# mLSTM chunk step: order of the intra-chunk product and the state update on the tensor, vector and scalar engines

A Trainium2 kernel in raw Bass, reviewed for correctness before it was run.

## The reference

~~~python
import math
import jax, jax.numpy as jnp
from jax import lax
import numpy as np
D_MODEL = 1024
BATCH = 1
SEQ = 1024
DEPTH = 1
M_HEADS = 4
M_QK_DIM = 128
M_V_DIM = 256
M_QK = M_HEADS * M_QK_DIM
M_WIDTH = M_HEADS * M_V_DIM
M_CHUNK = 64
CONV_WIDTH = 4
A_HEADS = 8
A_HEAD_DIM = 64
A_V_DIM = 2 * A_HEAD_DIM
A_QK = A_HEADS * 2 * A_HEAD_DIM
A_WIDTH = A_HEADS * A_V_DIM
Q_BLOCK = 128
ROPE_THETA = 500000.0
ROPE_DIMS = A_HEAD_DIM // 4
EPS = 1e-6
SPLIT_SIZES = (2 * M_QK, M_WIDTH, 4 * M_HEADS, M_WIDTH, M_WIDTH, A_QK, A_QK, A_WIDTH, A_WIDTH, 2 * D_MODEL)
IN_COLS = sum(SPLIT_SIZES)
kernel_name = "hybrid_mlstm_diffattn_gated_block"
def _rmsnorm(x, g):
    xf = x.astype(jnp.float32)
    y = xf * lax.rsqrt(jnp.mean(xf * xf, axis=-1, keepdims=True) + EPS)
    return (y * g.astype(jnp.float32)).astype(x.dtype)
def _rope_partial(x):
    S = x.shape[-2]
    half = ROPE_DIMS // 2
    inv = ROPE_THETA ** (-jnp.arange(0, ROPE_DIMS, 2, dtype=jnp.float32) / ROPE_DIMS)
    ang = jnp.arange(S, dtype=jnp.float32)[:, None] * inv[None, :]
    cos, sin = jnp.cos(ang), jnp.sin(ang)
    xf = x.astype(jnp.float32)
    x1, x2, rest = xf[..., :half], xf[..., half:ROPE_DIMS], xf[..., ROPE_DIMS:]
    out = jnp.concatenate([x1 * cos - x2 * sin, x2 * cos + x1 * sin, rest], axis=-1)
    return out.astype(x.dtype)
def _centred_dwconv(x, w, b):
    C = x.shape[-1]
    left = CONV_WIDTH // 2
    y = lax.conv_general_dilated(x, w[:, None, :].astype(x.dtype), window_strides=(1,),
                                 padding=[(left, CONV_WIDTH - 1 - left)],
                                 dimension_numbers=('NWC', 'WIO', 'NWC'), feature_group_count=C)
    return y + b.astype(x.dtype)
def _mlstm_chunkwise(q, k, v, i_pre, log_f):
    N, H, S, dk = q.shape
    dv = v.shape[-1]
    L = M_CHUNK
    nc = S // L
    f32 = jnp.float32
    q = q.astype(f32) * (dk ** -0.5)
    def chunk(t):
        return jnp.moveaxis(t.astype(f32).reshape(t.shape[:2] + (nc, L) + t.shape[3:]), 2, 0)
    qc, kc, vc, ic = chunk(q), chunk(k), chunk(v), chunk(i_pre)
    ac = jnp.cumsum(chunk(log_f), axis=-1)
    causal = jnp.tril(jnp.ones((L, L), dtype=bool))
    def body(carry, xs):
        C, n, m = carry
        qb, kb, vb, ib, ab = xs
        D = ab[..., :, None] - ab[..., None, :] + ib[..., None, :]
        D = jnp.where(causal, D, -jnp.inf)
        inter = ab + m[..., None]
        mj = jnp.maximum(inter, jnp.max(D, axis=-1))
        w_inter = jnp.exp(inter - mj)
        s = jnp.einsum('nhjd,nhsd->nhjs', qb, kb) * jnp.exp(D - mj[..., None])
        num = w_inter[..., None] * jnp.einsum('nhjd,nhde->nhje', qb, C) + jnp.einsum('nhjs,nhse->nhje', s, vb)
        den = w_inter * jnp.einsum('nhjd,nhd->nhj', qb, n) + jnp.sum(s, axis=-1)
        h = num / jnp.maximum(jnp.abs(den), jnp.exp(-mj))[..., None]
        A = ab[..., -1]
        g = A[..., None] - ab + ib
        m_new = jnp.maximum(A + m, jnp.max(g, axis=-1))
        wk = jnp.exp(g - m_new[..., None])
        decay = jnp.exp(A + m - m_new)
        C_new = decay[..., None, None] * C + jnp.einsum('nhs,nhsd,nhse->nhde', wk, kb, vb)
        n_new = decay[..., None] * n + jnp.einsum('nhs,nhsd->nhd', wk, kb)
        return (C_new, n_new, m_new), h
    init = (jnp.zeros((N, H, dk, dv), f32), jnp.zeros((N, H, dk), f32), jnp.zeros((N, H), f32))
    _, hs = lax.scan(body, init, (qc, kc, vc, ic, ac))
    return jnp.moveaxis(hs, 0, 2).reshape(N, H, S, dv)
def _diff_attention(q, k, v, lam):
    B, H, _, S, dh = q.shape
    nb = S // Q_BLOCK
    scale = dh ** -0.5
    qb = jnp.moveaxis(q.reshape(B, H, 2, nb, Q_BLOCK, dh), 3, 0)
    def block(qblk):
        s = jnp.einsum('bhcqd,bhckd->bhcqk', qblk, k).astype(jnp.float32) * scale
        p = jax.nn.softmax(s, axis=-1)
        a = p[:, :, 0] - lam * p[:, :, 1]
        return jnp.einsum('bhqk,bhke->bhqe', a, v.astype(jnp.float32))
    out = lax.map(block, qb)
    return jnp.moveaxis(out, 0, 2).reshape(B, H, S, 2 * dh).astype(v.dtype)
def _layer(x, layer_idx, pre_g, w_in, conv_w, conv_b, gate_b, m_norm_g, lambda_qk, a_norm_g,
           w_branch_m, w_branch_a, b_merge, w_out, post_g):
    B, S, _ = x.shape
    xn = _rmsnorm(x, pre_g)
    proj = xn @ w_in
    cuts = [int(c) for c in np.cumsum(SPLIT_SIZES)[:-1]]
    m_qk, m_v, m_g, m_o, m_z, a_q, a_k, a_v, a_z, g_merge = jnp.split(proj, cuts, axis=-1)
    m_qk = jax.nn.silu(_centred_dwconv(m_qk, conv_w, conv_b))
    mq, mk = jnp.split(m_qk, 2, axis=-1)
    mq = mq.reshape(B, S, M_HEADS, M_QK_DIM).transpose(0, 2, 1, 3)
    mk = mk.reshape(B, S, M_HEADS, M_QK_DIM).transpose(0, 2, 1, 3)
    mv = m_v.reshape(B, S, M_HEADS, M_V_DIM).transpose(0, 2, 1, 3)
    gates = (m_g.reshape(B, S, 4, M_HEADS) + gate_b).astype(jnp.float32).transpose(2, 0, 3, 1)
    i_fw, f_fw, i_bw, f_bw = gates[0], gates[1], gates[2], gates[3]
    q2 = jnp.concatenate([mq, jnp.flip(mq, 2)], axis=0)
    k2 = jnp.concatenate([mk, jnp.flip(mk, 2)], axis=0)
    v2 = jnp.concatenate([mv, jnp.flip(mv, 2)], axis=0)
    i2 = jnp.concatenate([i_fw, jnp.flip(i_bw, -1)], axis=0)
    lf2 = jax.nn.log_sigmoid(jnp.concatenate([f_fw, jnp.flip(f_bw, -1)], axis=0))
    h2 = _mlstm_chunkwise(q2, k2, v2, i2, lf2)
    h = h2[:B] + jnp.flip(h2[B:], 2)
    h = _rmsnorm(h.transpose(0, 2, 1, 3), m_norm_g.reshape(M_HEADS, M_V_DIM)).astype(x.dtype)
    h_a = jax.nn.sigmoid(m_o) * h.reshape(B, S, M_WIDTH) * jax.nn.silu(m_z)
    aq = _rope_partial(a_q.reshape(B, S, A_HEADS, 2, A_HEAD_DIM).transpose(0, 2, 3, 1, 4))
    ak = _rope_partial(a_k.reshape(B, S, A_HEADS, 2, A_HEAD_DIM).transpose(0, 2, 3, 1, 4))
    av = a_v.reshape(B, S, A_HEADS, A_V_DIM).transpose(0, 2, 1, 3)
    lam_init = 0.8 - 0.6 * math.exp(-0.3 * layer_idx)
    lq = lambda_qk.astype(jnp.float32)
    lam = jnp.exp(jnp.sum(lq[0] * lq[1])) - jnp.exp(jnp.sum(lq[2] * lq[3])) + lam_init
    o = _diff_attention(aq, ak, av, lam)
    o = _rmsnorm(o, a_norm_g).astype(jnp.float32) * (1.0 - lam_init)
    o = o.astype(x.dtype).transpose(0, 2, 1, 3).reshape(B, S, A_WIDTH)
    h_b = o * jax.nn.silu(a_z)
    g = jax.nn.sigmoid(g_merge + b_merge)
    g_a, g_b = jnp.split(g, 2, axis=-1)
    y = g_a * (h_a @ w_branch_m) + g_b * (h_b @ w_branch_a)
    out = y @ w_out
    return x + _rmsnorm(out, post_g)
def setup_inputs(seed: int = 0) -> dict:
    key = jax.random.key(seed)
    ks = jax.random.split(key, 16)
    f32 = jnp.float32
    nrm = lambda k, shp, s: (jax.random.normal(k, shp, f32) * s)
    x = nrm(ks[0], (BATCH, SEQ, D_MODEL), 1.0)
    pre_norm_g = 1.0 + nrm(ks[1], (DEPTH, D_MODEL), 0.02)
    w_in = nrm(ks[2], (DEPTH, D_MODEL, IN_COLS), D_MODEL ** -0.5)
    conv_w = nrm(ks[3], (DEPTH, CONV_WIDTH, 2 * M_QK), CONV_WIDTH ** -0.5)
    conv_b = nrm(ks[4], (DEPTH, 2 * M_QK), 0.02)
    f_base = jnp.linspace(3.0, 6.0, M_HEADS, dtype=f32)
    zero = jnp.zeros((M_HEADS,), f32)
    gate_base = jnp.stack([zero, f_base, zero, f_base])[None]
    gate_b = gate_base + nrm(ks[5], (DEPTH, 4, M_HEADS), 0.1)
    m_norm_g = 1.0 + nrm(ks[6], (DEPTH, M_WIDTH), 0.02)
    lambda_qk = nrm(ks[7], (DEPTH, 4, A_HEAD_DIM), 0.1)
    a_norm_g = 1.0 + nrm(ks[8], (DEPTH, A_V_DIM), 0.02)
    w_branch_m = nrm(ks[9], (DEPTH, M_WIDTH, D_MODEL), M_WIDTH ** -0.5)
    w_branch_a = nrm(ks[10], (DEPTH, A_WIDTH, D_MODEL), A_WIDTH ** -0.5)
    b_merge = nrm(ks[11], (DEPTH, 2 * D_MODEL), 0.02)
    w_out = nrm(ks[12], (DEPTH, D_MODEL, D_MODEL), D_MODEL ** -0.5)
    post_norm_g = 1.0 + nrm(ks[13], (DEPTH, D_MODEL), 0.02)
    return {"x": x, "pre_norm_g": pre_norm_g, "w_in": w_in, "conv_w": conv_w, "conv_b": conv_b,
            "gate_b": gate_b, "m_norm_g": m_norm_g, "lambda_qk": lambda_qk, "a_norm_g": a_norm_g,
            "w_branch_m": w_branch_m, "w_branch_a": w_branch_a, "b_merge": b_merge, "w_out": w_out,
            "post_norm_g": post_norm_g}
def reference(x, pre_norm_g, w_in, conv_w, conv_b, gate_b, m_norm_g, lambda_qk, a_norm_g,
              w_branch_m, w_branch_a, b_merge, w_out, post_norm_g):
    for l in range(DEPTH):
        x = _layer(x, l, pre_norm_g[l], w_in[l], conv_w[l], conv_b[l], gate_b[l], m_norm_g[l],
                   lambda_qk[l], a_norm_g[l], w_branch_m[l], w_branch_a[l], b_merge[l], w_out[l],
                   post_norm_g[l])
    return x
_drawn_inputs = setup_inputs
def setup_inputs(seed=0):
    import zlib
    import numpy as np
    out = dict(_drawn_inputs(seed))
    spreads = {}
    factors = {'conv_b': 7.969, 'm_norm_g': 7.125, 'a_norm_g': 4.69, 'b_merge': 8.0, 'post_norm_g': 3.88}
    for name, (base, spread) in spreads.items():
        noise = np.random.default_rng([zlib.crc32(name.encode()), seed]).standard_normal(out[name].shape)
        drawn = base * np.exp(spread * noise) if base else spread * noise
        out[name] = __import__('jax').numpy.asarray(drawn.astype(out[name].dtype))
    for name, factor in factors.items():
        out[name] = (out[name] * factor).astype(out[name].dtype)
    return out
~~~

## The kernel before

This version passed the check below.

Parts that the change does not touch are left out, as marked.

~~~python
import math
from contextlib import ExitStack
import numpy as np
import concourse.bass as bass
from concourse import mybir
P = 128
D = 1024
S = 1024
KT = D // P
ST = S // P
HALF = 512
MH, MQK, MV = 4, 128, 256
NC = S // P
AH, AD, AV = 8, 64, 128
CONV = 4
THETA, ROPE = 500000.0, AD // 4
EPS = 1e-6
LAM_INIT = 0.8 - 0.6 * math.exp(-0.3 * 0)
MASKED = -1e30
LARGEST = 80.0
SPLITS = (2 * MH * MQK, MH * MV, 4 * MH, MH * MV, MH * MV, 2 * AH * AD, 2 * AH * AD, AH * AV, AH * AV, 2 * D)
C_MQK, C_MV, C_MG, C_MO, C_MZ, C_AQ, C_AK, C_AV, C_AZ, C_GM, IN_COLS = (
    int(c) for c in np.cumsum((0,) + SPLITS))
G_M = 8
G_A = G_M + 8 * MH
G_GL = G_A + 4 * (AH - 1)
G_G = G_GL + 4
G_FA = G_G + 8
G_FB = G_FA + KT
G_O = G_FB + KT
G_END = G_O + KT
F32 = mybir.dt.float32
F32R = mybir.dt.float32r
ALU = mybir.AluOpType
ACT = mybir.ActivationFunctionType
AX_X = mybir.AxisListType.X
PASSES = ((0, 0), (0, 1), (1, 0))
QUARTER = 2 * P
QUARTERS = D // QUARTER
AHEAD = 6
SPLIT_K = 2
K_ID, K_REV, K_MASK, K_COS, K_SIN = 0, P, 2 * P, 4 * P, 4 * P + S
K_END = 4 * P + 2 * S
Q_B, Q_WINTER, Q_EMJ, Q_WK = range(4)
Q_ALL = 4
ROWS = 32 + MH
V_CW, V_CB, V_MG = 0, CONV * 2 * MH, (CONV + 1) * 2 * MH
V_BM, V_AG, V_ROWS = V_MG + KT, V_MG + 3 * KT, V_MG + 3 * KT + 1
PREP_DVE = ("wg_zero", "wg_hi", "wg_lo", "vecs", "conv0", "again", "bmerge", "pick",
# ... lines 50 to 52 left out
PREP_ACT = ("lam_exp", "exp_f", "ln_f", "decay", "w_inter", "emj", "w_k")
N_SMALL = 13
# ... lines 55 to 64 left out
V_ROUND = (0, 3)
# ... lines 66 to 70 left out
def hybrid_block(nc, x, pre_norm_g, w_in, conv_w, conv_b, gate_b, m_norm_g, lambda_qk, a_norm_g,
                 w_branch_m, w_branch_a, b_merge, w_out, post_norm_g, consts, out):
    ctx = ExitStack()
    with ctx:
        def sb(name, shape, dt=F32, at=ctx):
            return at.enter_context(nc.sbuf_tensor(name, shape, dt))
        def sem(name):
            return ctx.enter_context(nc.semaphore(name))
        def signal(name, per_head=1, base=0):
            return Signal(sem(name), per_head, base)
        spill_m = nc.dram_tensor("spill_m", [KT, P, S], F32, kind="Internal").ap()
        spill_a = nc.dram_tensor("spill_a", [KT, P, S], F32, kind="Internal").ap()
        m_rows = nc.dram_tensor("m_rows", [2, MH, S], F32, kind="Internal").ap()
        spill_g = nc.dram_tensor("spill_g", [2 * KT, P, S], F32, kind="Internal").ap()
# ... lines 85 to 148 left out
        kseq = sb("k_seq", [P, NC, P], at=m_scope)
        vS = sb("v_split", [P, 2, NC, MV + 2], F32R, at=m_scope)
        ab = sb("sigmoid_work", [P, 2, S], at=m_scope)
        zg = sb("gate_z", [P, 2, S], at=m_scope)
        hacc = sb("h_sum", [P, NC, MV], at=m_scope)
        wt = sb("w_exp", [P, 2, P], at=m_scope)
        pt = sb("pt_split", [P, 2, 2, P], F32R, at=m_scope)
        kw = sb("kw_split", [P, 2, 2, P], F32R, at=m_scope)
        num = sb("num", [P, 2, MV + 2], at=m_scope)
        cf = sb("state_f32", [P, 2, MV + 2], at=m_scope)
        cs = sb("state_split", [P, 2, 2, MV + 2], F32R, at=m_scope)
        sc = sb("scores", [P, NC // 2, 2, P], at=m_scope)
        dsm = sb("den", [P, 3, 2], at=m_scope)
        hc = sb("head_cols", [P, 16, Q_ALL], at=m_scope)
# ... lines 163 to 201 left out
        ps = ctx.enter_context(nc.psum_tensor("ps", [P, 8, HALF], F32))
# ... lines 203 to 239 left out
        score_done = signal("score_done", 4)
        score_kept = signal("score_kept", 4)
        w_done = signal("w_done", 8)
        ptf_done = signal("ptf_done", 8)
        pthi_done = signal("pthi_done", 8)
        ptlo_done = signal("ptlo_done", 8)
        kwhi_done = signal("kwhi_done", 7)
        kwlo_done = signal("kwlo_done", 7)
        inter_done = signal("inter_done", 7)
        intra_done = signal("intra_done", 8)
        upd_done = signal("upd_done", 7)
        intersc_done = signal("intersc_done", 7)
        num_done = signal("num_done", 8)
        den_chain = signal("den_chain", 24)
# ... lines 254 to 455 left out
        def _(pool):
            def split_weights(base, per_head, h, j):
# ... lines 458 to 469 left out
                for k in range(0, KT, SPLIT_K):
                    ks_ = slice(k, k + SPLIT_K)
                    lo = pool.tensor_tensor(wsp[b][:, 1, ks_], raw[b][:, ks_], wsp[b][:, 0, ks_].bitcast(F32),
                                            ALU.subtract)
                lo.then_inc(w_low, 1)
            def rope(hh, n):
# ... lines 476 to 502 left out
            def w_arguments(h):
                pool.wait_ge(w_arg_loaded, 32 * h + 32)
                for r in range(2):
                    for c in range(0, NC, 2):
                        at = w_arg[:, r, c * P:(c + 2) * P].rearrange("p (c j) -> p c j", c=2)
                        w = pool.tensor_tensor(at, masks_f[:, r].unsqueeze(1).to_broadcast([P, 2, P]), at, ALU.subtract)
                w.then_inc(w_arg_set, 1)
            w_arguments(0)
# ... lines 511 to 527 left out
            def split_out(n, j):
# ... lines 529 to 541 left out
                for k in range(0, KT, SPLIT_K):
                    ks_ = slice(k, k + SPLIT_K)
                    lo = pool.tensor_tensor(wo[n % 2][:, 1, ks_, cols], raw[b][:, ks_],
                                            wo[n % 2][:, 0, ks_, cols].bitcast(F32), ALU.subtract)
                lo.then_inc(w_low, 1)
            for n in range(QUARTERS):
# ... lines 548 to 550 left out
        def _(pe):
            def proj_half(base, per_head, h, j, half, moving=xs, amid=None, amid_at=KT // 2, begin=0, end=KT):
# ... lines 553 to 564 left out
                if end == KT:
                    mm.then_inc(proj_done, 1)
            def product(dst, st, mv, start=True, stop=True):
                for n, (a, b) in enumerate(PASSES):
                    mm = pe.matmul(dst, st(a), mv(b), start=(start and n == 0), stop=(stop and n == 2))
# ... lines 570 to 643 left out
            def v_rounds(h, e, first=False):
                g, _ = tile_no(G_M, 8, h, 6 + e)
                pe.wait_ge(proj_read, 2 * g + 2)
                for i in range(2):
                    tr_round(h, 4 + 4 * e + i, [vz[:, e, c * P:(c + 1) * P] for c in range(4 * i, 4 * i + 4)], first)
            def chunk(r, t):
                return t if r == 0 else NC - 1 - t
            def m_scores(h, t):
                if t == 0:
                    pe.wait_ge(qk_lo.sem, qk_lo.after(h, 1))
                    pe.wait_ge(tr_read.sem, tr_read.after(h - 1, 9))
                else:
                    pe.wait_ge(score_kept.sem, score_kept.after(h, t - 1))
                for r in range(2):
                    c = chunk(r, t)
                    sl = slice(c * P, (c + 1) * P)
                    mm = product(ps[:, 2, r * P:(r + 1) * P], lambda a: kT[:, a, sl], lambda b: qT[:, b, sl])
                mm.then_inc(score_done.sem, 1)
            def n_updates(h):
                pe.wait_ge(hcols.sem, hcols.after(h, 0))
                for c in range(NC):
                    at = MV + 4 + 2 * c
                    pe.matmul(ps[:, 7, at:at + 2], kseq[:, c], hc[:, c:16 - c:15 - 2 * c, Q_WK], start=True, stop=True)
            def m_products(h, t):
                if t > 0:
                    pe.wait_ge(clo_done.sem, clo_done.after(h, t - 1))
                    pe.wait_ge(num_done.sem, num_done.after(h, t - 1))
                    for r in range(2):
                        c = chunk(r, t)
                        sl = slice(c * P, (c + 1) * P)
                        mm = product(ps[:, (5, 3)[r], 0:MV + 2], lambda a: qT[:, a, sl], lambda b: cs[:, b, r, :])
                    mm.then_inc(inter_done.sem, 1)
                pe.wait_ge(ptlo_done.sem, ptlo_done.after(h, t))
                for r in range(2):
                    c = chunk(r, t)
                    mm = product(ps[:, (4, 7)[r], 0:MV + 2], lambda a: pt[:, a, r, :], lambda b: vS[:, b, c, :])
                mm.then_inc(intra_done.sem, 1)
                if t < NC - 1:
                    pe.wait_ge(kwlo_done.sem, kwlo_done.after(h, t))
                    if t > 0:
                        pe.wait_ge(state_done.sem, state_done.after(h, t - 1))
                    for r in range(2):
                        c = chunk(r, t)
                        mm = product(ps[:, 6, r * MV:(r + 1) * MV], lambda a: kw[:, a, r, :],
                                     lambda b: vS[:, b, c, 0:MV])
                    mm.then_inc(upd_done.sem, 1)
            def h_rounds(h, e):
                for i in range(2):
                    tr_round(h, 2 * e + i, [hacc[:, c, e * P:(e + 1) * P] for c in range(4 * i, 4 * i + 4)],
                             first=(e == 0))
            def m_head(h, last):
                proj_half(G_M, 8, h, 0, 0, amid=lambda: v_rounds(h - 1, 1))
                m_scores(h, 0)
                n_updates(h)
                for t in range(NC):
                    proj_half(G_M, 8, h, (t + 1) // 2, (t + 1) % 2)
                    m_products(h, t)
                    if t + 1 < NC // 2:
                        m_scores(h, t + 1)
                proj_half(G_M, 8, h, 4, 1)
                proj_half(G_M, 8, h, 5, 0)
                pe.wait_ge(num_done.sem, num_done.after(h, NC - 1))
                pe.wait_ge(hs_done.sem, hs_done.after(h))
                h_rounds(h, 0)
                proj_half(G_M, 8, h, 5, 1)
                h_rounds(h, 1)
                for half in range(2):
                    proj_half(G_M, 8, h, 6, half)
                proj_half(G_M, 8, h, 7, 0, amid=None if last else lambda: v_rounds(h, 0), amid_at=5)
                proj_half(G_M, 8, h, 7, 1, amid=None if last else lambda: k_rounds(h), amid_at=7)
            pe.wait_ge(prep_dve, prep_dve_at("col_bw"))
            proj_half(0, 0, 0, 7, 0, amid=lambda: v_rounds(-1, 0, first=True))
            proj_half(0, 0, 0, 7, 1, amid=lambda: k_rounds(-1))
            with pe.Fori(0, MH - 1) as h:
                m_head(h, False)
            m_head(MH - 1, True)
            def a_scores(h, q):
# ... lines 721 to 743 left out
            def pv(h, n):
# ... lines 745 to 749 left out
                for k in range(KT):
                    mm = product(ps[:, 7, 0:2 * P], lambda a: va[:, a, k, :], lambda b: at_s[:, b, k, :],
                                 start=(k == 0), stop=(k == KT - 1))
                mm.then_inc(a_pv.sem, 1)
# ... lines 754 to 756 left out
            def a_head(h, first, last):
# ... lines 758 to 772 left out
                for q in range(ST):
# ... lines 774 to 781 left out
                    if q < 5:
                        filler(q + 1, amid=(lambda: v_round(1)) if q == 0 else None)
                    elif q == 5:
                        filler(6, end=4)
# ... lines 786 to 833 left out
        def _(dve):
# ... lines 835 to 844 left out
            def x_low(t):
                for i in range(2):
                    dve.wait_ge(x_hi, 2 * t + i + 1)
                    dst = slice(4 * i, 4 * i + 4), slice(t * P, (t + 1) * P)
                    dve.tensor_tensor(xs[:, 1, dst[0], dst[1]],
                                      ps[:, 2 + 2 * (t % 2) + i, :].rearrange("p (k s) -> p k s", k=4),
                                      xs[:, 0, dst[0], dst[1]].bitcast(F32), ALU.subtract).then_inc(x_lo, 1)
            def wg_cols(part):
                return wgs[:, part].rearrange("p k (kind r x) -> p k r kind x", kind=2, r=2)[:, :, :, :, 0:MH]
            wg_v = wg[:].rearrange("p k (r kind m) -> p k r kind m", r=2, kind=2)
            def split_gate_weights():
# ... lines 856 to 862 left out
                for r in range(2):
                    for kind in range(2):
                        w = dve.tensor_tensor(wg_cols(1)[:, :, r, kind], wg_v[:, :, r, kind],
                                              wg_cols(0)[:, :, r, kind].bitcast(F32), ALU.subtract)
                mark(w, "wg_lo")
            dve.wait_ge(gain_done, 1)
# ... lines 869 to 926 left out
            def qk_low(hn, j):
                dve.wait_ge(qk_hi.sem, qk_hi.after(hn, j))
                dve.tensor_tensor((qT, kT)[j][:, 1], qkf[:, j], (qT, kT)[j][:, 0].bitcast(F32),
                                  ALU.subtract).then_inc(qk_lo.sem, 1)
            def v_low(hn, e):
                for i in range(2):
                    dve.wait_ge(tr_hi.sem, tr_hi.after(hn, 2 * e + i))
                    dve.tensor_tensor(vS[:, 1, 4 * i:4 * i + 4, e * P:(e + 1) * P],
                                      ps[:, (7, 2)[i], :].rearrange("p (c d) -> p c d", c=4),
                                      vS[:, 0, 4 * i:4 * i + 4, e * P:(e + 1) * P].bitcast(F32),
                                      ALU.subtract).then_inc(tr_read.sem, 1)
            dve.wait_ge(rows_set, 7)
            gate_rows(r_i, 0, ("i_fw", "i_bw"))
# ... lines 940 to 942 left out
            dve.wait_ge(prep_act, prep_act_at("ln_f"))
            mark(dve.scalar_tensor_tensor(r_f[:], r_f[:], 0.0, r_t[:], ALU.min, ALU.subtract), "log_f")
            after_step("log_f")
            mark(dve.tensor_tensor_scan(r_t[:], r_reset[:], r_f[:], 0.0, ALU.mult, ALU.add), "a")
            after_step("a")
            mark(dve.tensor_tensor(r_i[:], r_i[:], r_t[:], ALU.subtract), "b")
            mark(dve.tensor_copy(chunks(r_carry)[:, 1:NC, 0], chunks(r_t)[:, 0:NC - 1, P - 1]), "carry")
            after_step("carry")
# ... lines 951 to 954 left out
            after_step("m_prev")
            mark(dve.tensor_tensor(r_dec[:], r_mp[:], m_end, ALU.subtract), "decay")
            wide = [ROWS, NC, P]
            mark(dve.tensor_tensor(chunks(r_winter), r_mp[:].unsqueeze(2).to_broadcast(wide), chunks(r_m),
                                   ALU.subtract), "w_inter")
            mark(dve.tensor_tensor(r_t[:], r_t[:], r_m[:], ALU.add), "a_plus_m")
            mark(dve.tensor_tensor(chunks(r_wk), chunks(r_i), m_end.unsqueeze(2).to_broadcast(wide),
                                   ALU.subtract), "w_k")
            mark(dve.tensor_copy(r_reset[32:32 + MH], r_m[32:32 + MH, ::-1]), "m_rev")
            conv_taps(0, 0)
# ... lines 965 to 968 left out
            mark(dve.scalar_tensor_tensor(neglam[:], lams[:, 3:4], -LAM_INIT, lams[:, 2:3], ALU.add,
                                          ALU.subtract), "neglam")
            conv_final(0, 0)
            dve.wait_ge(prep_pe, 4)
# ... lines 973 to 981 left out
            ones_cols = ones[:, 0:2 * NC].rearrange("p (c two) -> p c two", two=2)
            dve.tensor_copy(vS[:, 0, :, MV:MV + 2], ones_cols)
            dve.tensor_scalar(vS[:, 1, :, MV:MV + 2], ones_cols, 0.0, None, ALU.mult)
            conv_final(0, 1)
            qk_low(0, 0)
            qk_low(0, 1)
            v_low(0, 1)
            def gate_clamp(h, e, part):
                g, _ = tile_no(G_M, 8, h, 2 * e + part)
                dve.wait_ge(proj_read, 2 * g + 2)
                src = rawb[:] if part == 0 else zg[:, e]
                if part == 0 and e == 1:
                    dve.wait_ge(gate_dve.sem, gate_dve.after(h, 2))
                dve.tensor_scalar(ab[:, part], src, -1.0, LARGEST, ALU.mult, ALU.min).then_inc(gate_dve.sem, 1)
            def gate_sum(h, e):
                dve.wait_ge(gate_act.sem, gate_act.after(h, 5 * e + 3))
                dve.tensor_tensor(ab[:, 1], ab[:, 0], ab[:, 1], ALU.add).then_inc(gate_dve.sem, 1)
            def gate_final(h, e):
                dve.wait_ge(gate_act.sem, gate_act.after(h, 5 * e + 4))
                dve.scalar_tensor_tensor(zg[:, e], zg[:, e], hg[:, e:e + 1], ab[:, 1], ALU.mult,
                                         ALU.mult).then_inc(gate_dve.sem, 1)
            def chunk(r, t):
                return t if r == 0 else NC - 1 - t
            def m_step(h, t):
                dve.wait_ge(w_done.sem, w_done.after(h, t))
                if t < NC // 2:
                    dve.wait_ge(score_done.sem, score_done.after(h, t))
                    scores = ps[:, 2, 0:2 * P].rearrange("p (r j) -> p r j", r=2)
                else:
                    dve.wait_ge(score_kept.sem, score_kept.after(h, NC - 1 - t))
                    scores = sc[:, NC - 1 - t, ::-1]
                dve.tensor_tensor(wt[:], scores, wt[:], ALU.mult).then_inc(ptf_done.sem, 1)
                dve.wait_ge(pthi_done.sem, pthi_done.after(h, t))
                dve.tensor_tensor(pt[:, 1], wt[:], pt[:, 0].bitcast(F32), ALU.subtract).then_inc(ptlo_done.sem, 1)
                if t < NC - 1:
                    dve.wait_ge(kwhi_done.sem, kwhi_done.after(h, t))
                    for r in range(2):
                        lo = dve.scalar_tensor_tensor(kw[:, 1, r], kseq[:, chunk(r, t)], hc[:, 8 * r + t, Q_WK:Q_WK + 1],
                                                      kw[:, 0, r].bitcast(F32), ALU.mult, ALU.subtract)
                    lo.then_inc(kwlo_done.sem, 1)
                if t == 1:
                    clear_pads()
                if t == 2:
                    gate_clamp(h, 0, 0)
                elif t == 4:
                    gate_clamp(h, 0, 1)
                elif t == 5:
                    gate_sum(h, 0)
                elif t == 6:
                    gate_final(h, 0)
                    gate_clamp(h, 1, 0)
                if t > 0:
                    dve.wait_ge(intersc_done.sem, intersc_done.after(h, t - 1))
                def add_intra(r):
                    src = ps[:, (4, 7)[r], 0:MV + 2]
                    if t > 0:
                        return dve.tensor_tensor(num[:, r], src, num[:, r], ALU.add)
                    return dve.tensor_copy(num[:, r], src)
                dve.wait_ge(intra_done.sem, intra_done.after(h, t))
                add_intra(0)
                if t < NC - 1:
                    dve.wait_ge(upd_done.sem, upd_done.after(h, t))
                    upd = ps[:, 6, :].rearrange("p (r e) -> p r e", r=2)
                    def nup(r):
                        at = MV + 4 + 2 * chunk(r, t) + r
                        return ps[:, 7, at:at + 1].to_broadcast([P, 2])
                    if t == 0:
                        dve.tensor_copy(cf[:, :, 0:MV], upd)
                        for r in range(2):
                            d = dve.tensor_copy(cf[:, r, MV:MV + 2], nup(r))
                    else:
                        dve.wait_ge(clo_done.sem, clo_done.after(h, t - 1))
                        for r in range(2):
                            dve.scalar_tensor_tensor(cf[:, r, 0:MV], cf[:, r, 0:MV], hd[:, 8 * r + t:8 * r + t + 1],
                                                     upd[:, r], ALU.mult, ALU.add)
                            d = dve.scalar_tensor_tensor(cf[:, r, MV:MV + 2], cf[:, r, MV:MV + 2],
                                                         hd[:, 8 * r + t:8 * r + t + 1], nup(r), ALU.mult, ALU.add)
                    d.then_inc(state_done.sem, 1)
                add_intra(1).then_inc(num_done.sem, 1)
                dve.wait_ge(num_done.sem, num_done.after(h, t))
                dve.tensor_scalar(dsm[:, 0], num[:, :, MV], -1.0, None, ALU.mult).then_inc(den_chain.sem, 1)
                dve.wait_ge(den_chain.sem, den_chain.after(h, 3 * t))
                for r in range(2):
                    d = dve.scalar_tensor_tensor(dsm[:, 1, r:r + 1], num[:, r, MV:MV + 1],
                                                 hc[:, 8 * r + t, Q_EMJ:Q_EMJ + 1], dsm[:, 0, r:r + 1],
                                                 ALU.max, ALU.max)
                d.then_inc(den_chain.sem, 1)
                dve.wait_ge(den_chain.sem, den_chain.after(h, 3 * t + 1))
                dve.reciprocal(dsm[:, 2], dsm[:, 1]).then_inc(den_chain.sem, 1)
                if t < NC - 1:
                    dve.wait_ge(chi_done.sem, chi_done.after(h, t))
                    dve.tensor_tensor(cs[:, 1], cf[:], cs[:, 0].bitcast(F32), ALU.subtract).then_inc(clo_done.sem, 1)
                dve.wait_ge(den_chain.sem, den_chain.after(h, 3 * t + 2))
                if t > 0:
                    dve.wait_ge(h_done.sem, h_done.after(h, t - 1))
                for r in range(2):
                    c = chunk(r, t)
                    if t < NC // 2:
                        d = dve.tensor_scalar(hacc[:, c], num[:, r, 0:MV], dsm[:, 2, r:r + 1], None, ALU.mult)
                    else:
                        d = dve.scalar_tensor_tensor(hacc[:, c], num[:, r, 0:MV], dsm[:, 2, r:r + 1], hacc[:, c],
                                                     ALU.mult, ALU.add)
                d.then_inc(h_done.sem, 1)
            def h_out(h, e):
                for k in (2 * e, 2 * e + 1):
                    i = k % 2
                    dve.wait_ge(tr_done.sem, tr_done.after(h, k))
                    dve.wait_ge(spilled_m[i], 16 * (2 * h + (e + 1)))
                    dve.tensor_tensor(hst[:, i], ps[:, (7, 2)[i], :], zg[:, e, i * HALF:(i + 1) * HALF],
# ... lines 1091 to 1110 left out
            def k_low(hh, comps=(0, 1)):
                for c in comps:
                    dve.wait_ge(a_qk_hi.sem, a_qk_hi.after(hh, c))
                    dve.tensor_tensor(ks[own[c], c, 1], qkf[own[c], 1], ks[own[c], c, 0].bitcast(F32),
                                      ALU.subtract).then_inc(a_qk_lo.sem, 1)
            def q_low(hh, c):
                dve.wait_ge(a_qk_hi.sem, a_qk_hi.after(hh, 2 + c))
                dve.tensor_tensor(qs[own[1 - c], c], qkf[own[c], 0], qs[own[c], c].bitcast(F32),
                                  ALU.subtract).then_inc(a_qk_lo.sem, 1)
            def m_head(h, last):
                dve.tensor_copy(hc[:], col[:, :, :, bass.ds(h, 1)].rearrange("p c q one -> p c (q one)")) \
# ... lines 1122 to 1176 left out
            def a_low_round(h, k, dst):
                dve.wait_ge(a_tr_hi.sem, a_tr_hi.after(h, k))
                dve.tensor_tensor(dst(1), ps[:, 6, :].rearrange("p (k s) -> p k s", k=4), dst(0).bitcast(F32),
                                  ALU.subtract).then_inc(a_tr_read.sem, 1)
            def v_dst(i):
                return lambda p: va[:, p, 4 * i:4 * i + 4, :]
            def at_dst(q, i):
                return lambda p: at_s[:, p, 4 * i:4 * i + 4, (q % 2) * P:(q % 2 + 1) * P]
            def o_square(h, n):
                dve.wait_ge(a_of.sem, a_of.after(h, n))
# ... lines 1187 to 1235 left out
            def h_low(n, k):
                h = (hT, xs)[n]
                dve.wait_ge(h_hi, KT * n + k + 1)
                dve.tensor_tensor(h[:, 1, k], h[:, 1, k].bitcast(F32), h[:, 0, k].bitcast(F32),
                                  ALU.subtract).then_inc(h_lo, 1)
            for k in range(KT):
                h_low(0, k)
            def merge(n, base):
                def pair(c):
                    for par in range(2):
# ... lines 1246 to 1258 left out
                        else:
# ... lines 1260 to 1263 left out
                            dve.tensor_tensor(ys[:, 1, bass.ds(2 * c + par, 1), :].rearrange("p one s -> p (one s)"), yd,
                                              ys[:, 0, bass.ds(2 * c + par, 1), :].rearrange(
                                                  "p one s -> p (one s)").bitcast(F32),
                                              ALU.subtract).then_inc(y_lo, 1)
                if n == 0:
                    for c in range(KT // 2):
# ... lines 1270 to 1307 left out
        def _(act):
# ... lines 1309 to 1311 left out
            def split_high(base, per_head, h, j):
                _, b = tile_no(base, per_head, h, j)
                act.wait_ge(raw_loaded[b], 16 * ((per_head // 2) * h + ((base + j) // 2 + 1)))
                act.activation(wsp[b][:, 0], raw[b][:], ACT.Copy).then_inc(w_high, 1)
            def read_half(base, per_head, h, j, half, dst, scale=1.0, bias=None):
                g, _ = tile_no(base, per_head, h, j)
                act.wait_ge(proj_done, 2 * g + half + 1)
                if bias is None:
                    act.activation(dst, ps[:, half, :], ACT.Copy, scale=scale).then_inc(proj_read, 1)
                else:
                    act.activation(dst, ps[:, half, :], ACT.Identity, bias=bias).then_inc(proj_read, 1)
# ... lines 1323 to 1332 left out
            def x_high(t):
                for i in range(2):
                    act.wait_ge(x_tr, 2 * t + i + 1)
                    act.activation(xs[:, 0, 4 * i:4 * i + 4, t * P:(t + 1) * P],
                                   ps[:, 2 + 2 * (t % 2) + i, :].rearrange("p (k s) -> p k s", k=4),
                                   ACT.Copy).then_inc(x_hi, 1)
            act.wait_ge(consts_set, 1)
            for t in range(ST):
# ... lines 1341 to 1357 left out
            def qk_high(hn, j):
                act.wait_ge(conv_dve.sem, conv_dve.after(hn, 10 + j))
                act.activation((qT, kT)[j][:, 0], qkf[:, j], ACT.Copy).then_inc(qk_hi.sem, 1)
            def read_conv_half(base, per_head, h, j, tile, half):
                at = CONV // 2 + half * HALF
                read_half(base, per_head, h, tile, half, conv_in[j][:, at:at + HALF])
            def k_rows(h):
                for i in range(2):
                    act.wait_ge(tr_done.sem, tr_done.after(h, 6 + i))
                    act.activation(kseq[:, 4 * i:4 * i + 4], ps[:, (7, 2)[i], :].rearrange("p (c d) -> p c d", c=4),
                                   ACT.Copy).then_inc(tr_read.sem, 1)
            def v_high(h, e):
                for i in range(2):
                    act.wait_ge(tr_done.sem, tr_done.after(h, 4 + 4 * e + i))
                    act.activation(vS[:, 0, 4 * i:4 * i + 4, e * P:(e + 1) * P],
                                   ps[:, (7, 2)[i], :].rearrange("p (c d) -> p c d", c=4),
                                   ACT.Copy).then_inc(tr_hi.sem, 1)
            def read_gate(base, per_head, h, j, half, n, buf, bias):
                if half == 0 and not (isinstance(n, int) and n < 2):
# ... lines 1377 to 1423 left out
            v_high(-1, 1)
            def chunk(r, t):
                return t if r == 0 else NC - 1 - t
            def gate_exp_ln(h, e, part):
                act.wait_ge(gate_dve.sem, gate_dve.after(h, 4 * e + part))
                exp_ln(ab[:, part], gate_act.sem, gate_act.after(h, 5 * e + 2 * part))
            def gate_exp(h, e):
                act.wait_ge(gate_dve.sem, gate_dve.after(h, 4 * e + 2))
                act.activation(ab[:, 1], ab[:, 1], ACT.Exp, scale=-1.0).then_inc(gate_act.sem, 1)
            def read_oz(h, n):
                j, half = divmod(n, 2)
                cols = slice(half * HALF, (half + 1) * HALF)
                if n == 4:
                    act.wait_ge(gate_dve.sem, gate_dve.after(h, 0))
                read_half(G_M, 8, h, j, half, rawb[:, cols] if j % 2 == 0 else zg[:, j // 2, cols])
            def read_qk(h, j, half, last):
                if not last:
                    read_conv_half(G_M, 8, h, j, 4 + j, half)
                else:
                    read_rope(G_M, 8, h, 0, 2 * j, half)
            def m_step(h, t, last):
                if t == 0:
                    act.wait_ge(hcols.sem, hcols.after(h, 0))
                    act.wait_ge(w_arg_set, h + 1)
                else:
                    act.wait_ge(ptlo_done.sem, ptlo_done.after(h, t - 1))
                for r in range(2):
                    c = chunk(r, t)
                    a = act.activation(wt[:, r], w_arg[:, r, c * P:(c + 1) * P], ACT.Exp,
                                       bias=hc[:, 8 * r + t, Q_B:Q_B + 1])
                a.then_inc(w_done.sem, 1)
                act.wait_ge(ptf_done.sem, ptf_done.after(h, t))
                if t > 0:
                    act.wait_ge(intra_done.sem, intra_done.after(h, t - 1))
                act.activation(pt[:, 0], wt[:], ACT.Copy).then_inc(pthi_done.sem, 1)
                if t < NC // 2:
                    act.activation(sc[:, t], ps[:, 2, 0:2 * P].rearrange("p (r j) -> p r j", r=2),
                                   ACT.Copy).then_inc(score_kept.sem, 1)
                if t < NC - 1:
                    if t > 0:
                        act.wait_ge(upd_done.sem, upd_done.after(h, t - 1))
                    else:
                        act.wait_ge(tr_read.sem, tr_read.after(h - 1, 7))
                    for r in range(2):
                        a = act.activation(kw[:, 0, r], kseq[:, chunk(r, t)], ACT.Copy,
                                           scale=hc[:, 8 * r + t, Q_WK:Q_WK + 1])
                    a.then_inc(kwhi_done.sem, 1)
                if t == 3:
                    gate_exp_ln(h, 0, 0)
                elif t == 5:
                    gate_exp_ln(h, 0, 1)
                elif t == 6:
                    gate_exp(h, 0)
                elif t == 7:
                    gate_exp_ln(h, 1, 0)
                if t < NC - 1:
                    read_oz(h, t + 1)
                else:
                    read_qk(h, 0, 0, last)
                if t > 0:
                    act.wait_ge(inter_done.sem, inter_done.after(h, t - 1))
                    act.wait_ge(h_done.sem, h_done.after(h, t - 1))
                    for r in range(2):
                        a = act.activation(num[:, r], ps[:, (5, 3)[r], 0:MV + 2], ACT.Copy,
                                           scale=hc[:, 8 * r + t, Q_WINTER:Q_WINTER + 1])
                    a.then_inc(intersc_done.sem, 1)
                if t < NC - 1:
                    act.wait_ge(state_done.sem, state_done.after(h, t))
                    act.activation(cs[:, 0], cf[:], ACT.Copy).then_inc(chi_done.sem, 1)
            own = (slice(0, AD), slice(AD, P))
            def k_high(hh):
                if is_zero(hh):
                    act.wait_ge(rope_k0, 3)
                else:
                    act.wait_ge(rope_done, 3 * (4 * hh + 3) + 3)
                for c in range(2):
                    act.activation(ks[own[c], c, 0], qkf[own[c], 1], ACT.Copy).then_inc(a_qk_hi.sem, 1)
            def q_high(hh, comps=(0, 1)):
                for c in comps:
                    act.activation(qs[own[c], c], qkf[own[c], 0], ACT.Copy).then_inc(a_qk_hi.sem, 1)
            def read_rope(base, per_head, h, hh, n, half):
                if half == 0 and not is_zero(hh):
# ... lines 1506 to 1569 left out
            def high_round(h, k, dst):
                act.wait_ge(a_tr.sem, a_tr.after(h, k))
                act.activation(dst, ps[:, 6, :].rearrange("p (k s) -> p k s", k=4), ACT.Copy).then_inc(a_tr_hi.sem, 1)
            def at_dst(q, i):
                return at_s[:, 0, 4 * i:4 * i + 4, (q % 2) * P:(q % 2 + 1) * P]
            def o_read(h, n):
                act.wait_ge(a_pv.sem, a_pv.after(h, n))
                if n > 0:
                    act.wait_ge(a_ost.sem, a_ost.after(h, 2 * (n - 1)))
                act.activation(of[:], ps[:, 7, 0:2 * P], ACT.Copy).then_inc(a_of.sem, 1)
            def o_rstd(h, n):
                act.wait_ge(a_ss.sem, a_ss.after(h, n))
# ... lines 1582 to 1644 left out
            def h_high(n, k):
                h = (hT, xs)[n]
                act.wait_ge(h_loaded[k], 16 * (n + 1))
                act.activation(h[:, 0, k], h[:, 1, k].bitcast(F32), ACT.Copy).then_inc(h_hi, 1)
            for c in range(4):
                for j in range(2):
                    act.activation(fbias[:, j:j + 1], bmerge[:, 8 + j + 2 * c:9 + j + 2 * c], ACT.Copy).then_inc(bias_set, 1)
                    act.wait_ge(bias_set, 2 * c + (j + 1))
                    for half in range(2):
                        read_gate(G_G, 2, c, j, half, 8 + j + 2 * c, qkf, fbias[:, j:j + 1])
                    h_high(0, 2 * c + j)
            def merge_pair(n, base, c):
                for par in range(2):
# ... lines 1658 to 1669 left out
                    if n == 1:
                        act.wait_ge(f_y, 2 * c + par + 1)
                        act.sem_inc(step_begun, 1)
                        act.activation(ys[:, 0, bass.ds(2 * c + par, 1), :].rearrange("p one s -> p (one s)"),
                                       ya[:, bass.ds(2 * c + par, 1), :].rearrange("p one s -> p (one s)"),
                                       ACT.Copy).then_inc(y_hi, 1)
            def merge(n, base):
                if n == 0:
# ... lines 1678 to 1706 left out
_INS = ["x", "pre_norm_g", "w_in", "conv_w", "conv_b", "gate_b", "m_norm_g", "lambda_qk", "a_norm_g",
# ... lines 1708 to 1725 left out
def kernel(**inputs):
# ... lines 1727 to 1731 left out
    args = [nc.dram_tensor(n, a.shape, mybir.dt.from_np(a.dtype), kind="ExternalInput").ap()
            for n, a in arrays.items()]
    out = nc.dram_tensor("out", (1, S, D), F32, kind="ExternalOutput").ap()
# ... lines 1735 to 1738 left out
~~~

## The change

The carried state is the serial path from one chunk to the next, so each step should finish its state update before it turns to the intra-chunk output. The scalar engine now makes the high part of the weighted keys before the high part of the score matrix, the vector engine makes the low parts in the same order, and the tensor engine runs the `upd` product ahead of the intra product. The vector engine folds `upd` and the normaliser update into `cf` on `upd_done` (and its own `clo_done`), before it waits for `intra_done`. It then adds the intra product into `num`, so the state split and the next inter product can start earlier.

~~~diff
--- before.py
+++ after.py
@@ -672,13 +672,8 @@
                         c = chunk(r, t)
                         sl = slice(c * P, (c + 1) * P)
                         mm = product(ps[:, (5, 3)[r], 0:MV + 2], lambda a: qT[:, a, sl], lambda b: cs[:, b, r, :])
                     mm.then_inc(inter_done.sem, 1)
-                pe.wait_ge(ptlo_done.sem, ptlo_done.after(h, t))
-                for r in range(2):
-                    c = chunk(r, t)
-                    mm = product(ps[:, (4, 7)[r], 0:MV + 2], lambda a: pt[:, a, r, :], lambda b: vS[:, b, c, :])
-                mm.then_inc(intra_done.sem, 1)
                 if t < NC - 1:
                     pe.wait_ge(kwlo_done.sem, kwlo_done.after(h, t))
                     if t > 0:
                         pe.wait_ge(state_done.sem, state_done.after(h, t - 1))
@@ -686,8 +681,13 @@
                         c = chunk(r, t)
                         mm = product(ps[:, 6, r * MV:(r + 1) * MV], lambda a: kw[:, a, r, :],
                                      lambda b: vS[:, b, c, 0:MV])
                     mm.then_inc(upd_done.sem, 1)
+                pe.wait_ge(ptlo_done.sem, ptlo_done.after(h, t))
+                for r in range(2):
+                    c = chunk(r, t)
+                    mm = product(ps[:, (4, 7)[r], 0:MV + 2], lambda a: pt[:, a, r, :], lambda b: vS[:, b, c, :])
+                mm.then_inc(intra_done.sem, 1)
             def h_rounds(h, e):
                 for i in range(2):
                     tr_round(h, 2 * e + i, [hacc[:, c, e * P:(e + 1) * P] for c in range(4 * i, 4 * i + 4)],
                              first=(e == 0))
@@ -1010,16 +1010,16 @@
                 else:
                     dve.wait_ge(score_kept.sem, score_kept.after(h, NC - 1 - t))
                     scores = sc[:, NC - 1 - t, ::-1]
                 dve.tensor_tensor(wt[:], scores, wt[:], ALU.mult).then_inc(ptf_done.sem, 1)
-                dve.wait_ge(pthi_done.sem, pthi_done.after(h, t))
-                dve.tensor_tensor(pt[:, 1], wt[:], pt[:, 0].bitcast(F32), ALU.subtract).then_inc(ptlo_done.sem, 1)
                 if t < NC - 1:
                     dve.wait_ge(kwhi_done.sem, kwhi_done.after(h, t))
                     for r in range(2):
                         lo = dve.scalar_tensor_tensor(kw[:, 1, r], kseq[:, chunk(r, t)], hc[:, 8 * r + t, Q_WK:Q_WK + 1],
                                                       kw[:, 0, r].bitcast(F32), ALU.mult, ALU.subtract)
                     lo.then_inc(kwlo_done.sem, 1)
+                dve.wait_ge(pthi_done.sem, pthi_done.after(h, t))
+                dve.tensor_tensor(pt[:, 1], wt[:], pt[:, 0].bitcast(F32), ALU.subtract).then_inc(ptlo_done.sem, 1)
                 if t == 1:
                     clear_pads()
                 if t == 2:
                     gate_clamp(h, 0, 0)
@@ -1029,17 +1029,13 @@
                     gate_sum(h, 0)
                 elif t == 6:
                     gate_final(h, 0)
                     gate_clamp(h, 1, 0)
-                if t > 0:
-                    dve.wait_ge(intersc_done.sem, intersc_done.after(h, t - 1))
                 def add_intra(r):
                     src = ps[:, (4, 7)[r], 0:MV + 2]
                     if t > 0:
                         return dve.tensor_tensor(num[:, r], src, num[:, r], ALU.add)
                     return dve.tensor_copy(num[:, r], src)
-                dve.wait_ge(intra_done.sem, intra_done.after(h, t))
-                add_intra(0)
                 if t < NC - 1:
                     dve.wait_ge(upd_done.sem, upd_done.after(h, t))
                     upd = ps[:, 6, :].rearrange("p (r e) -> p r e", r=2)
                     def nup(r):
@@ -1056,8 +1052,12 @@
                                                      upd[:, r], ALU.mult, ALU.add)
                             d = dve.scalar_tensor_tensor(cf[:, r, MV:MV + 2], cf[:, r, MV:MV + 2],
                                                          hd[:, 8 * r + t:8 * r + t + 1], nup(r), ALU.mult, ALU.add)
                     d.then_inc(state_done.sem, 1)
+                if t > 0:
+                    dve.wait_ge(intersc_done.sem, intersc_done.after(h, t - 1))
+                dve.wait_ge(intra_done.sem, intra_done.after(h, t))
+                add_intra(0)
                 add_intra(1).then_inc(num_done.sem, 1)
                 dve.wait_ge(num_done.sem, num_done.after(h, t))
                 dve.tensor_scalar(dsm[:, 0], num[:, :, MV], -1.0, None, ALU.mult).then_inc(den_chain.sem, 1)
                 dve.wait_ge(den_chain.sem, den_chain.after(h, 3 * t))
@@ -1451,15 +1451,8 @@
                     c = chunk(r, t)
                     a = act.activation(wt[:, r], w_arg[:, r, c * P:(c + 1) * P], ACT.Exp,
                                        bias=hc[:, 8 * r + t, Q_B:Q_B + 1])
                 a.then_inc(w_done.sem, 1)
-                act.wait_ge(ptf_done.sem, ptf_done.after(h, t))
-                if t > 0:
-                    act.wait_ge(intra_done.sem, intra_done.after(h, t - 1))
-                act.activation(pt[:, 0], wt[:], ACT.Copy).then_inc(pthi_done.sem, 1)
-                if t < NC // 2:
-                    act.activation(sc[:, t], ps[:, 2, 0:2 * P].rearrange("p (r j) -> p r j", r=2),
-                                   ACT.Copy).then_inc(score_kept.sem, 1)
                 if t < NC - 1:
                     if t > 0:
                         act.wait_ge(upd_done.sem, upd_done.after(h, t - 1))
                     else:
@@ -1467,8 +1460,15 @@
                     for r in range(2):
                         a = act.activation(kw[:, 0, r], kseq[:, chunk(r, t)], ACT.Copy,
                                            scale=hc[:, 8 * r + t, Q_WK:Q_WK + 1])
                     a.then_inc(kwhi_done.sem, 1)
+                act.wait_ge(ptf_done.sem, ptf_done.after(h, t))
+                if t > 0:
+                    act.wait_ge(intra_done.sem, intra_done.after(h, t - 1))
+                act.activation(pt[:, 0], wt[:], ACT.Copy).then_inc(pthi_done.sem, 1)
+                if t < NC // 2:
+                    act.activation(sc[:, t], ps[:, 2, 0:2 * P].rearrange("p (r j) -> p r j", r=2),
+                                   ACT.Copy).then_inc(score_kept.sem, 1)
                 if t == 3:
                     gate_exp_ln(h, 0, 0)
                 elif t == 5:
                     gate_exp_ln(h, 0, 1)
~~~

## The check

The check is the build for the chip, then a run in the instruction-level simulator with its race detector on. The run must end, and the outputs must be finite and agree with the reference within bounds. The ways it can end:

A. it passes
B. a data race: two accesses to the same memory (SBUF, PSUM or DRAM) that nothing orders, a PSUM bank conflict among them
C. a semaphore race: a wait that different increments can meet, or an increment or clear that is not ordered with a wait and can change what the wait sees
D. deadlock or hang: instructions wait on each other for ever, whether the build finds the cycle, the simulator stops, or the run times out
E. NaN or inf turns up in an output or on the way
F. wrong values: finite, but they differ from the reference by more than the check allows
G. a read of memory that was never written or still holds another tile's data, or an access out of bounds
H. the build refuses the kernel: no space, an operand or instruction that the hardware rules do not allow, or a check of the builder such as low-precision accumulation
I. the chip stops the program with an error

## The review, before the run

**Deadlock.** The new order agrees on all three engines.
- ACT runs exp, kw high, pt high. DVE runs wt, kw low, pt low, state, num. PE runs inter, upd, intra.
- ACT's kw high at t needs `upd_done` t-1. That upd needs kw low t-1 and `state_done` t-2. Every edge points to an earlier trip or an earlier place in the same trip.
- The gate work keeps its place after pt high and pt low, so its handshakes still close.

**Counts.** No increment was added or removed. Per head, `upd_done`, `kwhi_done`, `kwlo_done` and `inter_done` still get 7; `intra_done`, `ptlo_done` and `num_done` still get 8; `den_chain` gets 24.

**kw.** ACT overwrites `kw[:, 0]` after `upd_done` t-1, which implies PE has finished reading both halves and DVE has finished its low part. For t = 0, ACT passed the `inter_done` of trip 7 in the previous head, which follows upd 6 on PE. Safe.

**pt and wt.** `pt[:, 0]` waits for `ptf_done` t and `intra_done` t-1. `pt[:, 1]` follows `pthi_done`. The exp waits for `ptlo_done` t-1. Safe.

**cf and cs.** DVE changes `cf` only after `clo_done` t-1, hence after ACT's copy. ACT writes `cs[:, 0]` after it has waited for this trip's inter product, and DVE's low part follows `chi_done`. Safe.

**num.** The `intersc_done` wait moved but still precedes both `add_intra` calls. ACT's next write waits for `h_done`. Safe.

**Banks 2, 3, 4, 5 and 6.** Scores in bank 2 are still released by `score_kept`. Bank 6 is rewritten after `state_done` t-1. Inter writes to banks 5 and 3 wait for `num_done` t-1. Bank 4 is read after `intra_done`, and its next write waits for a later `ptlo_done`. Safe.

**Bank 7: least trust.** It holds two things. The intra product for r = 1 goes to `ps[:, (4, 7)[r], 0:MV + 2]`, columns 0 to 257. The normaliser updates from `n_updates` sit at `at = MV + 4 + 2 * c`, columns 260 to 275. DVE reads the latter in `nup(r)`, as `ps[:, 7, at:at + 1]`.

Before the change, DVE passed `dve.wait_ge(intra_done.sem, intra_done.after(h, t))` before it reached `nup`, so PE was out of bank 7. The next write there, intra t+1, waited for `ptlo_done` t+1, which DVE issues after the state update.

Now the state block waits only for `upd_done` t (and its own `clo_done`), and PE issues upd before intra. PE's only gate for intra t is `ptlo_done` t, which DVE signals before the state update. After `upd_done`, PE writes banks 4 and 7 while DVE reads bank 6 and then `nup` in bank 7. `intra_done` is awaited only after `state_done` is raised. Nothing orders the two in either direction, for t = 0 to 6.

The overlap is also likely in time. After upd, PE spends three matmuls of 258 columns on bank 4, at least 320 ns when warm, then a similar span on bank 7. DVE's first 256-column update takes roughly (120 + 256) / 0.96, about 390 ns, before its first `nup` read. At t = 0 the 512-column copy takes about 660 ns, followed by two `nup` reads.

The columns are disjoint, so byte overlap alone would show nothing. The Trainium skill's PSUM page says that a TensorE write and a VectorE access collide on the same bank and quadrant even at different columns, and that the hardware does not arbitrate. Both accesses span all 128 partitions, so every quadrant is shared.

**Numerics and initialisation.** The arithmetic is unchanged. `first_mm` clears bits, not data, so the normaliser columns survive. `n_updates` precedes upd on PE, so `nup` is written when read.

Chances: A 17%, B 76%, C 2%, D 2%, E 0.5%, F 1%, G 0.5%, H 0.5%, I 0.5%.

Forecast: B

## The result

The version failed with a data race.

~~~text
PsumBankConflict: PSUM bank conflict (core 0): DVE READ(ps) and the earlier PE WRITE(ps) both use PSUM bank 7, partitions 0-31, and nothing orders them: the earlier instruction is PE instruction #638 and engine DVE is only synchronized with PE instructions through #632. Two engines may not access one 2048-byte PSUM bank within the same 32-partition quadrant at the same time, reads included and whether or not their bytes overlap (here partitions 0-127 on PE and 0-127 on DVE): the bank is one single-ported RAM per partition and the hardware does not arbitrate. On trn2 the NEFF runs to completion and NRT reports TRAINIUM_NC_ERROR_TYPE_PSUM_COLLISION (NRT_EXEC_COMPLETED_WITH_ERR, code 1004), a colliding read can return corrupted data and a colliding Activation or DVE write is mostly dropped; measured for every pairing of a PE write, an Activation read or write and a DVE read or write in one block, clean across quadrants and across banks. Order the two with a semaphore wait, or put them on different banks. (neuron-cc's scheduler fences such pairs, in a pass concourse does not run; Tile serializes the accesses to each PSUM bank.)
Prior Instruction I-1759 :  PE Matmult out=[dt.float32@ps_set+3584:[[4096, 128], [1, 258]]] in=[dt.float32r@v_split_set+1806:[[4128, 128], [1, 258]], dt.float32r@pt_split_set+384:[[512, 128], [1, 128]]] start_tensor_calc=False stop_tensor_calc=True tile_size=(128, 128) tile_position=(0, 0)  update:S[intra_done]++1
Current Instruction I-6086 : DVE TensorCopy out=[dt.float32@state_f32_set+256:[[516, 128], [1, 2]]] in=[dt.float32@ps_set+3844:[[4096, 128], [0, 2]]] 
~~~

## The repair

A later version passed the same check. Against the failing version:

~~~diff
--- before.py
+++ after.py
@@ -657,19 +657,19 @@
                 for r in range(2):
                     c = chunk(r, t)
                     sl = slice(c * P, (c + 1) * P)
                     mm = product(ps[:, 2, r * P:(r + 1) * P], lambda a: kT[:, a, sl], lambda b: qT[:, b, sl])
                 mm.then_inc(score_done.sem, 1)
             def n_updates(h):
                 pe.wait_ge(hcols.sem, hcols.after(h, 0))
                 for c in range(NC):
                     at = MV + 4 + 2 * c
-                    pe.matmul(ps[:, 7, at:at + 2], kseq[:, c], hc[:, c:16 - c:15 - 2 * c, Q_WK], start=True, stop=True)
+                    pe.matmul(ps[:, 3, at:at + 2], kseq[:, c], hc[:, c:16 - c:15 - 2 * c, Q_WK], start=True, stop=True)
             def m_products(h, t):
                 if t > 0:
                     pe.wait_ge(clo_done.sem, clo_done.after(h, t - 1))
                     pe.wait_ge(num_done.sem, num_done.after(h, t - 1))
                     for r in range(2):
                         c = chunk(r, t)
                         sl = slice(c * P, (c + 1) * P)
                         mm = product(ps[:, (5, 3)[r], 0:MV + 2], lambda a: qT[:, a, sl], lambda b: cs[:, b, r, :])
                     mm.then_inc(inter_done.sem, 1)
@@ -1024,43 +1024,43 @@
                 if t == 2:
                     gate_clamp(h, 0, 0)
                 elif t == 4:
                     gate_clamp(h, 0, 1)
                 elif t == 5:
                     gate_sum(h, 0)
                 elif t == 6:
                     gate_final(h, 0)
                     gate_clamp(h, 1, 0)
+                if t > 0:
+                    dve.wait_ge(intersc_done.sem, intersc_done.after(h, t - 1))
                 def add_intra(r):
                     src = ps[:, (4, 7)[r], 0:MV + 2]
                     if t > 0:
                         return dve.tensor_tensor(num[:, r], src, num[:, r], ALU.add)
                     return dve.tensor_copy(num[:, r], src)
                 if t < NC - 1:
                     dve.wait_ge(upd_done.sem, upd_done.after(h, t))
                     upd = ps[:, 6, :].rearrange("p (r e) -> p r e", r=2)
                     def nup(r):
                         at = MV + 4 + 2 * chunk(r, t) + r
-                        return ps[:, 7, at:at + 1].to_broadcast([P, 2])
+                        return ps[:, 3, at:at + 1].to_broadcast([P, 2])
                     if t == 0:
                         dve.tensor_copy(cf[:, :, 0:MV], upd)
                         for r in range(2):
                             d = dve.tensor_copy(cf[:, r, MV:MV + 2], nup(r))
                     else:
                         dve.wait_ge(clo_done.sem, clo_done.after(h, t - 1))
                         for r in range(2):
                             dve.scalar_tensor_tensor(cf[:, r, 0:MV], cf[:, r, 0:MV], hd[:, 8 * r + t:8 * r + t + 1],
                                                      upd[:, r], ALU.mult, ALU.add)
                             d = dve.scalar_tensor_tensor(cf[:, r, MV:MV + 2], cf[:, r, MV:MV + 2],
                                                          hd[:, 8 * r + t:8 * r + t + 1], nup(r), ALU.mult, ALU.add)
                     d.then_inc(state_done.sem, 1)
-                if t > 0:
-                    dve.wait_ge(intersc_done.sem, intersc_done.after(h, t - 1))
                 dve.wait_ge(intra_done.sem, intra_done.after(h, t))
                 add_intra(0)
                 add_intra(1).then_inc(num_done.sem, 1)
                 dve.wait_ge(num_done.sem, num_done.after(h, t))
                 dve.tensor_scalar(dsm[:, 0], num[:, :, MV], -1.0, None, ALU.mult).then_inc(den_chain.sem, 1)
                 dve.wait_ge(den_chain.sem, den_chain.after(h, 3 * t))
                 for r in range(2):
                     d = dve.scalar_tensor_tensor(dsm[:, 1, r:r + 1], num[:, r, MV:MV + 1],
                                                  hc[:, 8 * r + t, Q_EMJ:Q_EMJ + 1], dsm[:, 0, r:r + 1],
~~~

## Which parts matter

Each of these was run through the same check:

- the repair without its part at lines 1056 to 1057 (from `if t > 0:`) of the failing version: passed the check
- only the part of the repair at lines 1043 to 1043 (from `return ps[:, 7, at:at + 1].to_broadcast([P, 2])`) of the failing version: failed with a data race ("PsumBankConflict: PSUM bank conflict (core 0): DVE READ(ps) and the earlier Activation READ(ps) both use PSUM bank 3, partitions 0-31, and nothing orders them: the earlier instruction is Activation instruction #108 and engine DVE is only synchronized with Activation instructions through #104. Two engines may not access one 2048-byte PSUM bank within the same 32-partition quadrant at the same time, reads included and whether or not their bytes overlap (here partitions 0-127 on Activation and 0-127 on DVE): the bank is one single-ported RAM per partition a")
- the repair without its part at lines 666 to 666 (from `pe.matmul(ps[:, 7, at:at + 2], kseq[:, c], hc[:, c:16 - c:15 - 2 * c, `) of the failing version: gave wrong values ("output 0 (1, 1024, 1024): relative error 2.662e-01 (under 2e-2 is asked for); farthest at (0, 127, 171): -0.15004047751426697 for -9.86185359954834")
- the repair without its part at lines 1033 to 1033 (from `def add_intra(r):`) of the failing version: failed with a data race ("PsumBankConflict: PSUM bank conflict (core 0): DVE READ(ps) and the earlier Activation READ(ps) both use PSUM bank 3, partitions 0-31, and nothing orders them: the earlier instruction is Activation instruction #108 and engine DVE is only synchronized with Activation instructions through #104. Two engines may not access one 2048-byte PSUM bank within the same 32-partition quadrant at the same time, reads included and whether or not their bytes overlap (here partitions 0-127 on Activation and 0-127 on DVE): the bank is one single-ported RAM per partition a")
- only the part of the repair at lines 666 to 666 (from `pe.matmul(ps[:, 7, at:at + 2], kseq[:, c], hc[:, c:16 - c:15 - 2 * c, `) of the failing version: failed with a data race, as before
- only the part of the repair at lines 1033 to 1033 (from `def add_intra(r):`) of the failing version: failed with a data race, as before

## Why

**The fault.** The change moved two things around PSUM bank 7. On PE, the upd product now comes before the intra product. On DVE, `dve.wait_ge(intra_done.sem, intra_done.after(h, t))` now comes after the state block instead of before it. The state block still reads bank 7 through `nup(r)`, which returns `ps[:, 7, at:at + 1]`. The intra product for r = 1 still writes `ps[:, (4, 7)[r], 0:MV + 2]`.

**The two instructions.** Each `ps` bank is 512 columns, so bank 7 starts at 3584.
- The DVE read is at 3844, column 260, which is `MV + 4 + 2 * chunk(0, 0) + 0`. It writes `state_f32` at 256, that is `cf[:, 0, MV:MV + 2]`. This is the `tensor_copy` from `nup(0)` at t = 0.
- The matmul writes 258 columns from 3584. It reads `v_split` at 1806 = 7 × 258, chunk 7, and `pt_split` at 384, low part with r = 1. Chunk 7 with r = 1 is t = 0. This is the last pass of the intra product, the one that raises `intra_done`.

**The order of events.** At t = 0 PE finishes upd and raises `upd_done`. Its only gate for intra is `ptlo_done`, which DVE raised before the state block. DVE passes `upd_done`, copies bank 6 into `cf`, then reads bank 7. Meanwhile PE runs six intra matmuls, three per direction. The message fits: DVE is synchronized through PE #632 and the conflict is with #638, six later. The columns are disjoint, but the bank and its quadrants are shared.

**The repair.** It moves the normaliser columns to bank 3, where the inter product for r = 1 lives. This orders the accesses instead of hiding them. PE's next inter write to bank 3 waits for `num_done` of the trip before, which follows `nup`. ACT reads bank 3 into `num[:, 1]`, so DVE must wait for `intersc_done` before `nup`; hence the wait moved up.

**What the runs of parts decide.**
- Line 1043 alone (read from bank 3) met a new conflict, ACT's read of bank 3 against DVE's, although the late `intersc_done` wait was still there. The late wait is therefore not enough. The counts #104 to #108 fit trip 1, where `pt` high is followed by the score copy, `read_oz` and two `num` activations.
- Without line 1033 the same conflict appeared. That variant also deletes the late wait, so DVE has no `intersc_done` wait at all.
- Without line 666 the race was gone, but the values were wrong, with a relative error of 2.662e-01. DVE then reads columns of bank 3 that `n_updates` does not fill. `x_low` shows that whole bank being used earlier, which fits finite stale data.
- Lines 666 or 1033 alone failed as before, since `nup` stayed in bank 7.
- Leaving out the deletion at lines 1056 to 1057 still passed. It only removes a second wait on a value already reached.

Lines 666 and 1033 are therefore needed within this repair. The repair without line 1043 was not run; by the code, `nup` would then still read bank 7 before the `intra_done` wait, as in the two single-line runs that failed as before.

**Not settled.** The message does not name the head. Keeping the columns in bank 7 and awaiting `intra_done` before the state block should also remove the race, as in the earlier version, but it would bring back the delay; not run with the new PE order. No timing is shown.

## On a chip

Yes, where the two accesses meet in time: the Trainium skill's PSUM page says a TensorE write and a VectorE read of one bank and quadrant collide even at disjoint columns. The run then completes with status 1004 and the colliding read can return wrong data, here the normaliser update going into `cf`. No chip run of this kernel is shown, so how often they meet is not known.

## The review in hindsight

The forecast and the cause were right. The deciding step was to treat bank 7 as one resource with two tenants, the intra product in columns 0 to 257 and the normaliser updates in 260 to 275. The review then asked what the moved `intra_done` wait had been protecting besides its own data. It noted that PE's only gate for intra is `ptlo_done`, raised before the state block, and concluded that "Nothing orders the two in either direction, for t = 0 to 6."

The tool stopped at the first of these places, the `nup` copy at t = 0, the first of the two `nup` reads that the review had listed after the 512-column copy. The remaining banks it called safe drew no message before this one, and the repaired version, which keeps the new order of the products, passed. No real flaw shows in the review.

## What to carry to other kernels

When a wait moves past other instructions, list every PSUM bank those instructions touch, not only the data the wait was named for: the wait may have been keeping another engine out of a bank that holds something else. Count ownership by bank and quadrant, since disjoint columns do not help. When a small tenant moves to another bank, change its writer and its reader together and order it against every engine that uses the new bank, readers included; three of the partial repairs here failed with a second conflict or with wrong values, and two more with the first race.
